# A change to a kernel

A Trainium2 kernel in Tile. Each change is traced through the code before it is run; then its result is given, and at the end why.

## The inputs

From the reference program:

~~~python
D_MODEL = 1024
BATCH = 1
SEQ = 128
DEPTH = 1
DEC_BATCH = 1
DEC_SEQ = 512
PAST_LEN = 128
GRID_W = 64
ML_HEADS = 4
ML_DIM = 1024
ML_HEAD_DIM = ML_DIM // ML_HEADS
SC_DIM = 1024
CONV_W = 3
D_FF = 2816
CHUNK = 128
N_MOD = 9
N_DIR = 2
EPS = 1e-6
Q_OFF = 0
K_OFF = Q_OFF + ML_DIM
V_OFF = K_OFF + ML_DIM
O_OFF = V_OFF + ML_DIM
IG_OFF = O_OFF + ML_DIM
FG_OFF = IG_OFF + N_DIR * ML_HEADS
B_OFF = FG_OFF + N_DIR * ML_HEADS
C_OFF = B_OFF + SC_DIM
X_OFF = C_OFF + SC_DIM
GML_OFF = X_OFF + SC_DIM
GSC_OFF = GML_OFF + D_MODEL
IN_COLS = GSC_OFF + D_MODEL
kernel_name = "hybrid_mlstm_shortconv_diffusion_step"
_drawn_inputs = setup_inputs
def setup_inputs(seed: int = 0) -> dict:
    key = jax.random.key(seed)
    ks = jax.random.split(key, 24)
    f32 = jnp.float32
    D = D_MODEL
    def nrm(k, shape, s):
        return jax.random.normal(k, shape, f32) * s
    fbias = jnp.tile(jnp.linspace(3.0, 6.0, ML_HEADS, dtype=f32), N_DIR)
    return {
        'x_prompt': nrm(ks[0], (BATCH, SEQ, D), 1.0),
        'x_sample': nrm(ks[1], (DEC_BATCH, DEC_SEQ, D), 1.0),
        'state_C': nrm(ks[2], (DEC_BATCH, DEPTH, N_DIR, ML_HEADS, ML_HEAD_DIM, ML_HEAD_DIM), 0.5),
        'state_n': nrm(ks[3], (DEC_BATCH, DEPTH, N_DIR, ML_HEADS, ML_HEAD_DIM), 0.5),
        'state_m': nrm(ks[4], (DEC_BATCH, DEPTH, N_DIR, ML_HEADS), 1.0),
        'c': nrm(ks[5], (DEC_BATCH, D), 1.0),
        'c_ctx': nrm(ks[6], (D,), 1.0),
        'w_mod': nrm(ks[7], (DEPTH, D, N_MOD * D), 0.5 * D ** -0.5),
        'b_mod': nrm(ks[8], (DEPTH, N_MOD * D), 0.02),
        'norm_g': 1.0 + nrm(ks[9], (DEPTH, 3, D), 0.02),
        'ffn1_w1': nrm(ks[10], (DEPTH, D, 2 * D_FF), D ** -0.5),
        'ffn1_w2': nrm(ks[11], (DEPTH, D_FF, D), D_FF ** -0.5),
        'w_in': nrm(ks[12], (DEPTH, D, IN_COLS), D ** -0.5),
        'b_in': nrm(ks[13], (DEPTH, IN_COLS), 0.02).at[:, FG_OFF:B_OFF].add(fbias),
        'conv_w': nrm(ks[14], (DEPTH, CONV_W, SC_DIM), CONV_W ** -0.5),
        'conv_b': nrm(ks[15], (DEPTH, SC_DIM), 0.02),
        'ml_norm': 1.0 + nrm(ks[16], (DEPTH, ML_DIM), 0.02),
        'w_ml_out': nrm(ks[17], (DEPTH, ML_DIM, D), ML_DIM ** -0.5),
        'w_sc_out': nrm(ks[18], (DEPTH, SC_DIM, D), SC_DIM ** -0.5),
        'w_o': nrm(ks[19], (DEPTH, D, D), D ** -0.5),
        'ffn2_w1': nrm(ks[20], (DEPTH, D, 2 * D_FF), D ** -0.5),
        'ffn2_w2': nrm(ks[21], (DEPTH, D_FF, D), D_FF ** -0.5),
        'final_norm': 1.0 + nrm(ks[22], (D,), 0.02),
    }
def setup_inputs(seed=0):
    import zlib
    import numpy as np
    out = dict(_drawn_inputs(seed))
    spreads = {}
    factors = {'state_n': 5.871, 'state_m': 3.057, 'conv_b': 8.0, 'ml_norm': 8.0, 'final_norm': 2.824}
    for name, (base, spread) in spreads.items():
        noise = np.random.default_rng([zlib.crc32(name.encode()), seed]).standard_normal(out[name].shape)
        drawn = base * np.exp(spread * noise) if base else spread * noise
        out[name] = __import__('jax').numpy.asarray(drawn.astype(out[name].dtype))
    for name, factor in factors.items():
        out[name] = (out[name] * factor).astype(out[name].dtype)
    return out
~~~

## The kernel

This version passes the check below. Parts that the changes do not touch are left out, as marked.

~~~python
from contextlib import ExitStack
import concourse.bass as bass
import concourse.tile as tile
from concourse import mybir
from concourse._compat import with_exitstack
F32 = mybir.dt.float32
F32R = mybir.dt.float32r
AF = mybir.ActivationFunctionType
OP = mybir.AluOpType
P = 128
D = 1024
KT = 8
# ... lines 13 to 15 left out
NCH = T // P
DFF = 2816
NFF = DFF // P
NH = 4
# ... lines 20 to 35 left out
def mixer_step(ctx: ExitStack, tc: tile.TileContext, x_prompt, x_sample, state_C, state_n, state_m,
# ... lines 37 to 40 left out
    V, A, G, PE = nc.vector, nc.scalar, nc.gpsimd, nc.tensor
# ... lines 42 to 57 left out
    def split(raw, hi, lo):
        A.copy(hi, raw)
        V.tensor_sub(lo, raw, f32(hi))
# ... lines 61 to 65 left out
    def drain(left=0):
        while len(fill) > left:
            fill.pop(0)["emit"]()
# ... lines 69 to 76 left out
    def cast_more(upto):
        load_more()
        while ptr["cast"] < min(upto, ptr["held"] + OPB, ptr["cap"], len(ops)):
# ... lines 80 to 90 left out
            split(o["ap"], hi[:, :w], lo[:, :w])
# ... lines 92 to 95 left out
    def op():
# ... lines 97 to 101 left out
        return optile.pop(n)
# ... lines 103 to 112 left out
    def run(prog):
        for el in prog:
# ... lines 115 to 132 left out
        for el in prog:
# ... lines 134 to 149 left out
    def step(fn):
        return element([], [], fn)
    def weave(main, extra):
        n, m = len(main), len(extra)
        e = 0
        out = []
        for i, el in enumerate(main):
            el = dict(el, fill=[])
            out.append(el)
            while e < m and e * n < (i + 1) * m:
                if extra[e]["raws"] or out[-1] is not el:
                    out.append(extra[e])
                else:
                    el["fill"].append(extra[e])
                e += 1
        return out + extra[e:]
# ... lines 166 to 171 left out
    def pair_ops(r1=0, r2=1, e1=None):
        e1 = e1 or V
        def total(key, engine, fn, a, b):
            def src(o):
                g = o["group"].setdefault(r1, {})
# ... lines 177 to 193 left out
    ACT_OF = {"A11": "11", "A12": "21", "A22": "T4", "S1": "T1", "S2": "T2", "S3": "T3", "S4": "22"}
    ORDER = ("A11", "S1", "S2", "A12", "S3", "S4", "A22")
    EARLY = ("A11", "A12", "S1", "S2", "S3", "S4", "A22")
    HB = {}
# ... lines 198 to 204 left out
    def flush():
        while late:
            late.pop(0)()
    def relax(left=1):
        while lazy and len(lazy) >= left:
            lazy.pop(0)()
    def pair_steps(order, ev, spare_v):
        S = {}
        def prod(name, ps, start):
            hi, lo = op()
            for kk in range(4):
                three(ps[:, :HT], hi, lo, kk, HB[ACT_OF[name]][kk], start and kk == 0, kk == 3)
        for name in order:
# ... lines 218 to 235 left out
            elif name == "S3":
                prod(name, S["c"], False)
                S["c22"] = t3()
                if spare_v:
# ... lines 240 to 252 left out
    def pair_el(load1, load2, ev, e1=None, spare_v=False):
        po = pair_ops(e1=e1)
        def emit():
            nf = len(fill)
            for i, _ in enumerate(pair_steps(ORDER, ev, spare_v)):
                relax(7 - i)
                drain(nf - nf * (i + 1) // 7)
        return dict(element([load1, load2], [po[name] for name in ORDER], emit), pair=True)
    def tile_ops(nk, t=0):
        out = []
        for k0 in range(0, nk, 4):
            n = min(4, nk - k0) * P
            out.append({"raws": [0], "n": n,
                        "src": (lambda k0, n: lambda o: rtile[o["base"] + t][:, k0 * P:k0 * P + n])(k0, n)})
        return out
    def unit(w, nk, acts, h, ev, points=()):
        ps = big()
        for k in range(nk):
            three(ps[:, :HT], *w[k // 4], k % 4, acts(k, h), k == 0, k == nk - 1)
            if k in points:
                points[k]()
        ev(h, ps[:, :HT])
    def plain_acts(k, h):
        if h == 0:
            return HB["11" if k < 4 else "21"][k % 4]
        return HB["12" if k < 4 else "22"][k % 4]
    def head_el(blocks, chain, work, mid=()):
        pre, nb = len(mid) // 2, len(blocks)
        order = [None] * pre + [0, 1, 2] + [None] * (len(mid) - pre) + list(range(3, nb))
        points = 4 * nb - 6
        at_ = {t: i for i, t in enumerate(order) if t is not None}
        def emit():
            flush()
            n = {"i": 0}
            def take(u, i):
                u["emit"](raw(el["base"] + i))
                rdone.add(el["base"] + i)
                load_more()
            def some(*_):
                n["i"] += 1
                if n["i"] == 3 and soon:
                    soon.pop(0)()
                while len(work) > 0 and n["i"] * total >= points * (total - len(work) + 1):
                    work.pop(0)()
            total = len(work)
            ev = lambda t: lambda h_, ps: blocks[t][1](h_, ps)
            hold()
            for i in range(pre):
                take(mid[i], i)
            w = [[op()] for t in range(3)]
            ps = [big() for t in range(3)]
            for k in range(KT):
                if k == 4:
                    for t in range(3):
# ... lines 307 to 315 stand in the diff
            chain[2]()
            for i in range(pre, len(mid)):
                take(mid[i], 3 + i)
            chain[3]()
            for t in range(3):
                unit(w[t], KT, plain_acts, 1, ev(t), {3: some, 7: some})
                release(2)
            for t in range(3, nb):
                w = [op(), op()]
                unit(w, KT, plain_acts, 0, ev(t), {3: some, 7: some})
                unit(w, KT, plain_acts, 1, ev(t), {3: some, 7: some})
            while work:
                work.pop(0)()
            for f in chain[4:]:
                f()
        loads = [b[0] for b in blocks]
        loads = [u["raws"][0] for u in mid[:pre]] + loads[:3] + [u["raws"][0] for u in mid[pre:]] + loads[3:]
        oa = [dict(tile_ops(KT, at_[t])[i], raws=[at_[t]]) for i in range(2) for t in range(3)]
        ob = [dict(o, raws=[at_[t]]) for t in range(3, nb) for o in tile_ops(KT, at_[t])]
        el = dict(element(loads, oa + ob, emit), calm=True)
        return el
    def blocks_of(p):
        return [(p[i], lambda h, ps, i=i: p[2](i, h, ps)) for i in range(2)]
    def halves_el(loads, nk, acts, ev, after):
        per = (nk + 3) // 4
        def emit():
            flush()
            squares()
            hold()
            ws = []
            for m in range(len(loads)):
                w = [op() for _ in range(per)]
                ws.append(w)
                unit(w, nk, acts, 0, lambda h, ps, m=m: ev(m, h, ps))
                squares()
                after(0, m)
            n = 6 // len(loads)
            at_ = {"i": 0}
            def nxt():
                after(1, at_["i"])
                at_["i"] += 1
            for m in range(len(loads)):
                pts = {nk // 2 - 1: nxt} if n == 2 else {}
# ... lines 359 to 411 left out
    rows = {}
    at = 0
    for name, ap, n in (("ng", norm_g, 24), ("ml", ml_norm, 8), ("cw", conv_w, 24), ("cb", conv_b, 8),
                        ("n0", state_n, 16)):
        G.dma_start(vec[at:at + n, :], dap(ap, 0, [[P, n], [1, P]]))
        rows[name] = at
# ... lines 418 to 450 left out
    def col(name, i):
        return vT[:, rows[name] + i:rows[name] + i + 1]
# ... lines 453 to 553 left out
    def with_units(main, units, spare=0):
# ... lines 555 to 558 left out
        for i, el in enumerate(main):
            el = dict(el, raws=list(el["raws"]), fill=list(el.get("fill", ())))
            now, post = post[:1], post[1:]
            while e < m and e * n < (i + 1) * m:
# ... lines 563 to 565 left out
                for j, fn in enumerate(fns):
# ... lines 567 to 571 left out
                    el["fill"].append(step(go))
                post += [step(f) for f in more]
# ... lines 574 to 577 left out
        return out + [step(lambda: lazy.extend(p["emit"] for p in post))]
    def gain(n, sc, k0=0, nk=KT):
        def f():
            g = vT[:, rows["ng"] + KT * n + k0:rows["ng"] + KT * n + k0 + nk]
            o = gcol[:, n, k0:k0 + nk]
            V.tensor_scalar(o, modT[:, sc, k0:k0 + nk], 1.0, None, op0=OP.add)
            V.tensor_mul(o, o, g[:, :, None].to_broadcast([P, nk, 2]))
        return f
    def half_gate(ch):
        def f():
            V.tensor_scalar(modT[:, ch], modT[:, ch], 0.5, None, op0=OP.mult)
# ... lines 589 to 592 left out
    OPS_H = ("11", "21", "22", "T1", "T2", "T3", "T4")
# ... lines 594 to 599 left out
    def hpair(o):
        return (hpool(o).tile([P, HT], F32R, name="H" + o + "h", bufs=4),
                hpool(o).tile([P, HT], F32R, name="H" + o + "l", bufs=4))
# ... lines 603 to 624 left out
            V.tensor_scalar(dg[:, :c1 - c0], ident[:, c0:c1], rc, None, op0=OP.mult)
            out.append((dg, c1 - c0, dst))
        return out
    def spread(dgs):
        p = aux()
        for dg, n, dst in dgs:
            PE.matmul(p[:, dst:dst + n], ones, dg[:, :n], start=True, stop=True)
        return p
    N = {}
    def scale_x(h, k, rb):
        a, b = HALVES[h]
        t = utile()
        V.tensor_mul(t, X[k][:, a:b], rb[:, :HT])
        N[h, k] = t
    def modulate(h, k, n, sh, engine="A"):
        t = N[h, k]
        for a, b, cd in (((0, P, 1), (P, HT, 0)) if h == 0 else ((0, HT, 0),)):
            sc_, bi_ = gcol[:, n, k, cd:cd + 1], modT[:, sh, k, cd:cd + 1]
            if engine == "A":
                A.activation(t[:, a:b], t[:, a:b], AF.Identity, scale=sc_, bias=bi_)
            else:
                V.tensor_scalar(t[:, a:b], t[:, a:b], sc_, bi_, op0=OP.mult, op1=OP.add)
    def put(o, kk, src):
        HB.setdefault(o, [None] * 4)[kk] = hl = hpair(o)
        split(src, *hl)
    def left_lists(n, sh):
        sc_ = lambda *ks: [lambda k=k: scale_x(0, k, N["rb", 0]) for k in ks]
        md = lambda *ks: [lambda k=k: modulate(0, k, n, sh, "AAV"[k % 3]) for k in ks]
        sp = lambda *ks: [lambda k=k: put("11" if k < 4 else "21", k % 4, N[0, k]) for k in ks]
        return [[stat_fn(0)], [rows_fn(0)] + sc_(0, 1, 2), sc_(3, 4) + md(0, 1), sc_(5, 6) + md(2) + sp(0),
                sc_(7) + md(3, 4) + sp(1, 2), md(5, 6) + sp(3, 4), md(7) + sp(5, 6, 7)]
    def stat_fn(h):
        def f():
            r = stats(h)
            N["dg", h] = diags([(r[:, i:i + 1], 0, P, a - HALVES[h][0]) for i, a in enumerate(PIECES[h])])
        return f
    def rows_fn(h):
        def f():
            N["rb", h] = spread(N["dg", h])
        return f
    def right_chain(n, sh):
        def all_of(*fs):
            def f():
# ... lines 668 to 686 stand in the diff
        def t2(k):
            V.tensor_sub(N["T", k], N[1, k + 4], N["T", k])
        def t3_(k):
            V.tensor_sub(N[1, k], N[1, k + 4], N[1, k])
        def t4(k):
            V.tensor_sub(N["T", k], N[0, k + 4], N["T", k])
        ks = range(4)
        work = [lambda k=k: t1(k) for k in ks] + [lambda k=k: put("T1", k, N["T", k]) for k in ks]
        work += [lambda k=k: t3_(k) for k in ks] + [lambda k=k: put("T3", k, N[1, k]) for k in ks]
# ... lines 696 to 703 stand in the diff
        o = HALVES[h][0]
        for a, b, cd in parts:
            V.scalar_tensor_tensor(X[m][:, o + a:o + b], ps[:, a:b], modT[:, g, m, cd:cd + 1],
                                   X[m][:, o + a:o + b], op0=OP.mult, op1=OP.add)
        if last:
            SQ.append(lambda: square(m, h))
            if "yon" in PO:
                PO["y"](m, h)
    def squares():
        while SQ:
            SQ.pop(0)()
    GROUPS = (6, 6, 6, 4)
    def ffn(w1, w2, g, lists, head_of, e1=None):
        head, els, f0 = [], [], 0
        for size in GROUPS:
            U = {}
            grp = []
            for j in range(size):
                sa = {}
                def ev(mi, h, src, sa=sa, j=j, U=U):
                    if mi == 0:
                        sa[h] = t3()
                        A.activation(sa[h], src, AF.Silu)
                    else:
                        V.tensor_mul(sa[h], src, sa[h])
                        def put_u():
                            U[j, h] = hl = (PO["u"].tile([P, HT], F32R, name="Uh", bufs=12),
                                            PO["u"].tile([P, HT], F32R, name="Ul", bufs=12))
                            split(sa[h], *hl)
                        lazy.append(put_u)
                p = (w_load(w1, 0, KT, (f0 + j) * P, 2 * DFF), w_load(w1, 0, KT, DFF + (f0 + j) * P, 2 * DFF), ev)
                if f0 + j < 3:
                    head.extend(blocks_of(p))
                else:
                    grp.append(pair_el(*p, e1 if f0 == 0 else None))
            acts = lambda k, h, U=U: U[k, h]
            ld = lambda m, f0=f0, size=size: w_load(w2, f0 * P, size, m * P, D)
            last = f0 + size == NFF
            w2s = [plain_el(ld(m), size, acts, lambda h, ps, m=m, last=last: add_x(m, h, ps, g, last))
                   for m in range(KT if not last else 2)]
            w2s[0] = dict(w2s[0], calm=False)
            if last:
                w2s.append(halves_el([ld(m) for m in range(2, KT)], size, acts,
                                     lambda m, h, ps: add_x(m + 2, h, ps, g, True), lists))
            els.append((grp, w2s))
            f0 += size
        return head_of(head), els
    def after_lists(n, sh):
        lists = left_lists(n, sh)
        def after(h, i):
            if h == 1:
# ... lines 755 to 762 stand in the diff
        PO["u"] = PO["u_x"].enter_context(pool("u"))
    open_u()
    early_x = ExitStack()
    early = early_x.enter_context(pool("early", side="right"))
    for k in range(KT):
        X[k] = xp.tile([P, T], F32, name="x", bufs=KT)
    ss = cst.tile([P, NCH], F32, name="ss")
    ssq = cst.tile([P, NCH, 2], F32, name="ssq")
    XI = {}
    def x_load(ch):
        for q in range(2):
            t = XI[ch, q] = ring.tile([P, 512], F32, name=("wh", "wl")[q], bufs=OPB)
            nc.sync.dma_start(t, dap(x_prompt, 512 * q, [[D, P], [1, 512]]) if ch == 0 else
                              dap(x_sample, (ch - 1) * P * D + 512 * q, [[D, P], [1, 512]]))
    def first(ch):
        def f():
            sl = slice(ch * P, (ch + 1) * P)
            for q in range(2):
                p, scr = aux(), aux()
                for k in range(4):
                    PE.transpose(p[:, k * P:(k + 1) * P], XI[ch, q][:, k * P:(k + 1) * P], ident)
                A.activation(scr, XI[ch, q], AF.Square, accum_out=ssq[:, ch, q:q + 1])
                for k in range(4):
                    (A.copy if k == 3 else V.tensor_copy)(X[4 * q + k][:, sl], p[:, k * P:(k + 1) * P])
            V.tensor_add(ss[:, ch:ch + 1], ssq[:, ch, 0:1], ssq[:, ch, 1:2])
        return f
    def first_rows():
        A.activation(ss, ss, AF.Sqrt, scale=1.0 / D, bias=eps)
        V.reciprocal(ss, ss)
        r = lambda ch: ss[:, ch:ch + 1]
        N["dg", 0] = diags([(r(0), 0, P, 0), (r(1), 0, P, P), (r(2), 0, 64, 256)])
        N["dg", 1] = diags([(r(2), 64, P, 0), (r(3), 0, P, 64), (r(4), 0, P, 192)])
    def first_scale(h, k):
        return lambda: scale_x(h, k, N["rb", h])
    def first_mod(h, *ks):
        for k in ks:
            modulate(h, k, 0, SH1, "VA"[k % 2])
    def first_put(h, *ks):
        for k in ks:
            if h == 0:
                put("11" if k < 4 else "21", k % 4, N[0, k])
            elif k < 4:
                HB.setdefault("12", [None] * 4)[k] = hl = hpair("T4")
                split(N[1, k], *hl)
            else:
                put("22", k - 4, N[1, k])
    def first_head(blocks):
# ... lines 810 to 813 left out
        def half_rows(w, col0, k0):
            return lambda t: nc.sync.dma_start(t.rearrange("p (k n) -> p k n", k=4),
                                               dap(w, k0 * P * 2 * DFF + col0, [[2 * DFF, P], [P * 2 * DFF, 4], [1, P]]))
        def two(k0):
            def load(t):
                for i, col0 in enumerate((0, DFF)):
                    half_rows(ffn1_w1, col0, k0)(t[:, 512 * i:512 * i + 512])
# ... lines 821 to 826 left out
        def emit():
# ... lines 828 to 860 left out
            def lower(h, *ks):
                return [lambda: first_mod(h, *ks)] + [lambda k=k: first_put(h, k) for k in ks]
# ... lines 863 to 872 left out
            for ks in ((4, 5), (6, 7)):
                for f in lower(1, *ks):
# ... lines 875 to 886 left out
            def some(*_):
                n["i"] += 1
                while work and n["i"] * total >= 12 * (total - len(work) + 1):
                    work.pop(0)()
# ... lines 891 to 915 left out
    def close_early():
        early_x.close()
        PO["hq"] = ctx.enter_context(pool("hq", side="right"))
    uel = [element([load], [], emit) if i < 5 else step(lambda i=i, emit=emit: emit(EARLY_T["up", i]))
           for i, (load, emit) in enumerate(up)]
    fsc, fsh = [step(f) for f in fsc], [step(f) for f in fsh]
    for ch in range(NCH):
        x_load(ch)
    prog = [step(early_up), step(consts_in)] + [step(first(ch)) for ch in range(NCH)]
    prog += [step(first_rows), uel[0], step(consts_in2), step(rows_fn(0)), step(rows_fn(1))]
    sc_ = [step(first_scale(h, k)) for h, k in [(h, k) for h in (0, 1) for k in range(4)] +
           [(h, k) for h in (0, 1) for k in range(4, 8)]]
    prog += sc_[:3] + uel[1:2] + [step(early_low)] + sc_[3:6] + uel[2:3] + sc_[6:8] + uel[3:4] + fsc[:1] + sc_[8:10]
    prog += uel[4:5] + fsc[1:] + sc_[10:12] + uel[5:6] + sc_[12:14] + uel[6:7] + sc_[14:16] + uel[7:8] + fsh
    prog += [step(gain(0, SC1, 0, 4))]
    ptr["cap"] = 0
    head, els = ffn(ffn1_w1, ffn1_w2, G1, after_lists(1, SHM), first_head, G)
    prog += [head] + with_units(els[0][0], mod_units(G1)) + [step(lambda: relax(0)), step(half_gate(G1))]
# ... lines 934 to 938 left out
    prog.append(step(open_ma))
# ... lines 940 to 943 left out
    prog += with_units(main + w2s[:-1], mod_dve(SHM, (0, 1), ma_wide) + mod_dve(SCM, (0, 1), ma_wide) +
                   mod_dve(SH2, (0,), ma_wide), 2)
    prog += [step(gain(1, SCM)), step(lambda: PO["ma_x"].close()), w2s[-1]]
# ... lines 947 to 977 left out
    def open_h1():
        PO["h1"] = mx.enter_context(pool("h1"))
        PO["rw"] = ExitStack()
        PO["rows"] = PO["rw"].enter_context(pool("rows"))
# ... lines 982 to 985 left out
    def row(name):
        R[name] = PO["rows"].tile([36, T], F32, name="row_" + name)
        return R[name]
    def small(name):
        R[name] = PO["rows"].tile([36, NCH], F32, name="sm_" + name)
# ... lines 991 to 1104 left out
    HD = [dict() for _ in range(NH)]
    def q_pair(h, nm_, off):
        S = HD[h]
        def ev(mi, hf, src):
            col0 = off + h * DH + mi * P
            if hf == 0 or (nm_, mi) not in S:
                if nm_ in "qk":
                    S[nm_, mi] = xp.tile([P, T], F32, name="x", bufs=KT)
                else:
                    S[nm_, mi] = PO["h1"].tile([P, T], F32, name=nm_, bufs=2)
# ... lines 1115 to 1122 left out
    def w_load_(h, ch):
        def f():
            w = HD[h]["w", ch] = PO["h1"].tile([P, 2, P], F32, name="wt", bufs=5)
            G.dma_start(w, dap(nmd[:, :], h * T + ch * P, [[0, P], [32 * T, 2], [1, P]]))
# ... lines 1127 to 1130 left out
        def f():
            w = HD[h]["w", ch]
            for d in range(2):
                A.activation(w[:, d, :], w[:, d, :], AF.Exp, bias=ccol(E_C, ch, d, h))
        return f
    def head_steps(h):
        S = HD[h]
        els = []
        add = lambda *fs: els.append(step(lambda: [f() for f in fs]))
        def begin():
            mp = PO["mlp"]
            S["C"] = [None, None]
            for d in range(2):
                C = S["C"][d] = mp.tile([P, 2, DH + 1], F32, name=f"C{d}")
                G.dma_start(C[:, :, :DH], dap(state_C, (d * NH + h) * DH * DH, [[DH, P], [P * DH, 2], [1, DH]]))
                r0 = rows["n0"] + 8 * d + 2 * h
# ... lines 1147 to 1151 left out
            def f():
                p = aux()
                for dt in range(2):
                    PE.transpose(p[:, dt * P:(dt + 1) * P], S["v", dt][:, ch * P:(ch + 1) * P], ident)
                A.copy(PO["vt"][:, ch, :DH], p[:, :DH])
            return f
        def scores(ch):
            def f():
                sl = slice(ch * P, (ch + 1) * P)
                p = aux()
                for dt in range(2):
                    PE.matmul(p[:, :P], S["k", dt][:, sl], S["q", dt][:, sl], start=(dt == 0), stop=(dt == 1))
                S["p", ch] = PO["mlp"].tile([P, 2, P], F32, name="pt", bufs=NCH)
                V.tensor_mul(S["p", ch], S["w", ch], p[:, None, :P].to_broadcast([P, 2, P]))
            return f
        def k_tok(ch, *dirs):
            def f():
                sl = slice(ch * P, (ch + 1) * P)
                p = aux()
                for dt in range(2):
                    PE.transpose(p[:, dt * P:(dt + 1) * P], S["k", dt][:, sl], ident)
                for d in dirs:
                    kw = S["kw", ch, d] = PO["mlp"].tile([P, DH], F32, name="kw", bufs=3)
                    A.activation(kw, p[:, :DH], AF.Copy, scale=ccol(WK_C, ch, d, h))
            return f
        def num(ch, d):
            def f():
                mp = PO["mlp"]
                sl = slice(ch * P, (ch + 1) * P)
                if ch:
                    p2 = aux()
                    for dt in range(2):
                        PE.matmul(p2[:, :DH + 1], S["q", dt][:, sl], S["C"][d][:, dt, :],
                                  start=(dt == 0), stop=(dt == 1))
                p1 = aux()
                PE.matmul(p1[:, :DH + 1], S["p", ch][:, d, :], PO["vt"][:, ch, :], start=True, stop=True)
                if ch:
                    t2 = mp.tile([P, DH + 1], F32, name="t2", bufs=2)
                    A.activation(t2, p2[:, :DH + 1], AF.Copy, scale=ccol(WI_C, ch, d, h))
                    V.tensor_add(t2, p1[:, :DH + 1], t2)
                    src = t2
                else:
                    src = p1[:, :DH + 1]
                dd = mp.tile([P, 1], F32, name="dd", bufs=4)
                V.tensor_scalar(dd, src[:, DH:DH + 1], -1.0, ccol(EN_C, ch, d, h), op0=OP.mult, op1=OP.max)
                V.tensor_max(dd, src[:, DH:DH + 1], dd)
                V.reciprocal(dd, dd)
                hs = S["hs"][:, ch, :]
                if ch in S["seen"]:
                    V.scalar_tensor_tensor(hs, src[:, :DH], dd, hs, op0=OP.mult, op1=OP.add)
                else:
                    S["seen"].add(ch)
                    V.tensor_scalar(hs, src[:, :DH], dd, None, op0=OP.mult)
            return f
        def upd(ch, d):
            def f():
                kw = S["kw", ch, d]
                C = S["C"][d]
                if not ch:
                    C = PO["mlp"].tile([P, 2, DH + 1], F32, name="Cc")
                for dt in range(2):
                    p = aux()
                    PE.matmul(p[:, :DH + 1], kw[:, dt * P:(dt + 1) * P], PO["vt"][:, ch, :], start=True, stop=True)
                    if ch:
                        V.scalar_tensor_tensor(C[:, dt, :], C[:, dt, :], decB[:, 32 * d + h, ch:ch + 1],
                                               p[:, :DH + 1], op0=OP.mult, op1=OP.add)
                    else:
                        A.copy(C[:, dt, :], p[:, :DH + 1])
                if not ch:
                    G.dma_start(dap(new_C, (d * NH + h) * DH * DH, [[DH, P], [P * DH, 2], [1, DH]]), C[:, :, :DH])
                    G.tensor_copy(nout[:, 8 * d + 2 * h:8 * d + 2 * h + 2], C[:, :, DH])
            return f
        def sq_(ch):
            def f():
                if "ss" not in S:
                    S["ss"] = PO["mlp"].tile([P, NCH], F32, name="hss")
                scr = t3()
                A.activation(scr[:, :DH], S["hs"][:, ch, :], AF.Square, accum_out=S["ss"][:, ch:ch + 1])
            return f
        def rs_begin():
            x = S["ss"]
            w = S["rs"] = PO["mlp"].tile([P, 2, NCH], F32, name="hrs")
# ... lines 1234 to 1237 left out
        def rs_iter():
            x, y, t = S["ss"], S["rs"][:, 0], S["rs"][:, 1]
# ... lines 1240 to 1242 left out
        def hnorm():
            for ch in range(NCH):
                V.tensor_scalar(S["hs"][:, ch, :], S["hs"][:, ch, :], S["rs"][:, 0, ch:ch + 1], None, op0=OP.mult)
        def r_out(dt):
            def f():
                j = 2 * h + dt
                for c0, c1 in ((0, 2), (2, NCH)):
                    p = aux()
                    a, n = c0 * P, (c1 - c0) * P
                    for ch in range(c0, c1):
                        PE.transpose(p[:, ch * P - a:(ch + 1) * P - a], S["hs"][:, ch, dt * P:(dt + 1) * P], ident)
                    o = S["o", dt][:, a:a + n]
                    V.scalar_tensor_tensor(o, p[:, :n], col("ml", j), o, op0=OP.mult, op1=OP.mult)
                G.dma_start(rd[j], S["o", dt])
# ... lines 1257 to 1279 left out
        if h + 1 == NH:
            add(S["tail"].pop(0))
            add(S["tail"].pop(0))
# ... lines 1283 to 1288 left out
    def both(el, f):
        return step(lambda: (el["emit"](), f()))
# ... lines 1291 to 1294 left out
        G.memset(PO["vt"][:, :, DH:], 1.0)
    def close_ml():
        mx.close()
    gd = dr.tile([KT, P, T], F32, name="gd")
    def gml_pair(m):
        def ev(mi, h, src):
            t = t3()
            A.activation(t, src, AF.Sigmoid, bias=bias(GML_OFF + (m + mi) * P))
            G.dma_start(gd[m + mi][:, hsl(h)], t)
        return z_load(GML_OFF + m * P), z_load(GML_OFF + (m + 1) * P), ev
    CV = {}
    def cx_pair(m):
        def ev(mi, h, src):
            if mi == 0:
                CV["c", h] = t = t3()
                A.activation(t, src, AF.Identity, bias=bias(C_OFF + m * P))
                return
            u = CV["c", h]
            V.scalar_tensor_tensor(u, src, bias(X_OFF + m * P), u, op0=OP.add, op1=OP.mult)
            if h == 0:
                CV[m] = xp.tile([P, T], F32, name="x", bufs=KT)
            uc = CV[m][:, hsl(h)]
            w0, w2 = col("cw", m), col("cw", 2 * KT + m)
            def mid():
                A.activation(uc, u, AF.Identity, scale=col("cw", KT + m), bias=col("cb", m))
            def side(o, i, lo, hi, w):
                def f():
                    a, b = (o[:, :, 1:], i[:, :, :-1]) if lo else (o[:, :, :-1], i[:, :, 1:])
                    V.scalar_tensor_tensor(a, b, w, a, op0=OP.mult, op1=OP.add)
                return f
            segs = [(uc, u)] if h else [(uc[:, P:], u[:, P:])]
            segs = [(a.rearrange("p (r w) -> p r w", w=GW), b.rearrange("p (r w) -> p r w", w=GW))
                    for a, b in segs]
            if h == 0:
                segs.append((uc[:, None, :P], u[:, None, :P]))
            lazy.insert(h, mid)
            for o, i in segs:
                lazy.extend([side(o, i, True, False, w0), side(o, i, False, True, w2)])
        return z_load(C_OFF + m * P), z_load(X_OFF + m * P), ev
    h0 = head_q(0)
    chain, work = right_chain(1, SHM)
    prog.append(head_el([(gate_load, gate_ev)] + blocks_of(h0[0]) + blocks_of(h0[1]), chain, work,
                        mod_mid(GM, 0)))
# ... lines 1338 to 1349 stand in the diff
            jobs = [cx_pair(0), o_pair, cx_pair(1)]
        prog += weave([pair_el(*j) for j in jobs], head_steps(h))
    def n_out():
        p = aux()
        PE.transpose(p[:16, :P], nout, ident)
        t = tp.tile([16, P], F32, name="nrow")
        V.tensor_copy(t, p[:16, :P])
        G.dma_start(dap(new_n, 0, [[P, 16], [1, P]]), t)
    m2 = ExitStack()
    def open_m2():
        close_ml()
        PO["b"] = m2.enter_context(pool("b"))
    RB, PB, YB = {}, {}, {}
    def bpair():
        return (PO["b"].tile([P, HT], F32R, name="Bh", bufs=16), PO["b"].tile([P, HT], F32R, name="Bl", bufs=16))
    RT = {}
    def r_load(j):
        def f():
            RT[j] = xp.tile([P, T], F32, name="x", bufs=KT)
            G.dma_start(RT[j], rd[j])
        return f
    def r_in(j):
        def f():
            for h in range(2):
                RB[j, h] = bpair()
                split(RT[j][:, hsl(h)], *RB[j, h])
        return f
    GM_T = {}
    def g_load(m):
        def f():
            GM_T[m] = xp.tile([P, T], F32, name="x", bufs=KT)
            G.dma_start(GM_T[m], gd[m])
        return f
    def ml_ev(m):
        def ev(h, ps):
            t = GM_T[m][:, hsl(h)]
            V.tensor_mul(t, ps, t)
            if h == 1:
                G.dma_start(td[m], GM_T[m])
        return ev
    def bg_pair(m):
        def ev(mi, h, src):
            uc = CV[m + mi][:, hsl(h)]
            V.scalar_tensor_tensor(uc, src, bias(B_OFF + (m + mi) * P), uc, op0=OP.add, op1=OP.mult)
            def put_b():
                PB[m + mi, h] = bpair()
                split(uc, *PB[m + mi, h])
            lazy.append(put_b)
        return z_load(B_OFF + m * P), z_load(B_OFF + (m + 1) * P), ev
    GS = [None] * KT
    def gsc_pair(m):
        def ev(mi, h, src):
            if h == 0:
                GS[m + mi] = xp.tile([P, T], F32, name="x", bufs=KT)
            A.activation(GS[m + mi][:, hsl(h)], src, AF.Sigmoid, bias=bias(GSC_OFF + (m + mi) * P))
        return z_load(GSC_OFF + m * P), z_load(GSC_OFF + (m + 1) * P), ev
    TL = {}
    def t_in(m):
        def f():
            for h in range(2):
                TL[m, h] = t = t3()
                G.dma_start(t, td[m][:, hsl(h)])
        return f
    YO = (("11", "21"), ("T3", "T4"))
    def sc_ev(m):
        def ev(h, ps):
            g = GS[m][:, hsl(h)]
            t = TL[m, h]
            V.tensor_mul(g, ps, g)
            V.tensor_add(t, t, g)
            if h == 0:
                return
            for i in range(2):
                YB[m, i] = hpair(YO[i][m // 4])
                split(TL[m, i], *YB[m, i])
            if m:
                x_in(m - 1)
        return ev
    def x_in(m):
        X[m] = xp.tile([P, T], F32, name="x", bufs=KT)
        G.dma_start(X[m], xd[m])
    def m_wide():
        return [xp.tile([P, T], F32, name="x", bufs=KT)[:, :512]]
    def h_wide():
        return [hpool(o).tile([P, HT], F32, name="H" + o + "h", bufs=4)[:, :256] for o in ("T1", "T2")]
    def open_u2():
        m2.close()
        open_u()
    rs = list(HD[NH - 1]["tail"])
    for j in range(3):
        rs[j] = (lambda f, j: lambda: (f(), r_load(j)()))(rs[j], j)
# ... lines 1441 to 1447 stand in the diff
    prog.append(step(g_load(0)))
    prog += with_units(ml, mod_dve(GM, (1,), m_wide) + mod_dve(SH2, (1,), m_wide))
    for m in range(0, KT, 2):
# ... lines 1451 to 1457 stand in the diff
        sc[m]["fill"] = [step(t_in(m + 1))]
    wo = [plain_el(w_load(w_o, 0, KT, m * P, D), KT, y_acts, lambda h, ps, m=m: add_x(m, h, ps, GM, True))
          for m in range(5)]
    wo[0] = dict(wo[0], first=[lambda: x_in(KT - 1), open_u2])
    prog += with_units(sc + wo, mod_dve(SC2, (0, 1), h_wide) + mod_dve(G2, (1,), h_wide), 1)
    prog += [step(gain(2, SC2))]
    prog.append(halves_el([w_load(w_o, 0, KT, m * P, D) for m in range(5, KT)], KT, y_acts,
                          lambda m, h, ps: add_x(m + 5, h, ps, GM, True), after_lists(2, SH2)))
    FN, YT = [], {}
    def fn_in():
        for q in range(4):
            t = hpool(OPS_H[q]).tile([P, HT], F32, name="H" + OPS_H[q] + "h", bufs=4)
            G.dma_start(t[:, :256], dap(final_norm, q * 256, [[0, P], [1, 256]]))
            FN.append(t)
    def y_part(m, h):
        def f():
            p = aux()
            for i, a in enumerate(PIECES[h]):
                PE.transpose(p[:, i * P:(i + 1) * P], X[m][:, a:a + P], ident)
            q = m // 2
            for i in range(3):
                if m % 2 == 0:
                    YT[h, i, q] = hpool(OPS_H[q]).tile([P, HT], F32,
                                                       name="H" + OPS_H[q] + ("l" if h else "h"), bufs=4)
                V.tensor_mul(YT[h, i, q][:, (m % 2) * P:(m % 2 + 1) * P], p[:, i * P:(i + 1) * P],
                             FN[q][:, (m % 2) * P:(m % 2 + 1) * P])
        return f
    def y_out(h):
        def f():
            r = stats(h)
            for i, a in enumerate(PIECES[h]):
                for q in range(4):
                    t = YT[h, i, q]
                    if q == 3 or (q == 1 and h == 0):
                        A.activation(t[:, :256], t[:, :256], AF.Copy, scale=r[:, i:i + 1])
                    else:
                        V.tensor_scalar(t[:, :256], t[:, :256], r[:, i:i + 1], None, op0=OP.mult)
            for i, a in enumerate(PIECES[h]):
                p0 = 64 if (h, i) == (0, 2) else 0
                p1 = P if (h, i) != (1, 1) else 64
                for q in range(4):
                    n = p1 - p0
                    dst = dap(y_prompt, q * 256, [[D, P], [1, 256]]) if a == 0 else \
                        dap(y_sample, (a + p0 - P) * D + q * 256, [[D, n], [1, 256]])
                    (A if h and q % 2 else nc.sync).dma_start(dst, YT[h, i, q][p0:p1, :256])
        return f
    YQ = []
    def y_after(h, i):
        while len(YQ) > 1:
            YQ.pop(0)()
    def y_rest():
        while YQ:
            YQ.pop(0)()
# ... lines 1511 to 1516 left out
    prog += [head] + els[0][0] + [step(half_gate(G2))]
    for i in range(3):
        prog += els[i][1] + els[i + 1][0]
    prog += [step(fn_in), step(lambda: PO.update(yon=True))] + els[3][1]
    prog += [step(y_rest), step(y_out(1))]
    run(prog)
# ... lines 1523 to 1544 left out
~~~

## The check

Each version is built for the chip and then run in the instruction-level simulator with its race detector on. The run must end, and the outputs must be finite and agree with the reference within bounds. A version can fail by a data race, a semaphore race, a deadlock, NaN or inf, wrong values, a read of memory that it has not written, or a refusal by the build. The simulator fills memory that was never written with NaN and refuses most reads of bytes that still belong to an earlier tile. Tile gives a tile its slot at its first write; tiles of one tag take their slots in the order in which the code first writes them, while other ready work may be reordered; a deadlock over slots is found when the kernel is built. The race detector takes semaphore waits and drains, with what follows from them, as order. Queue order serves between TensorE's matmuls and transposes, except in the row-tile case below; on another engine it does not order a compute instruction's write after an earlier compute instruction's read, whatever the distance. It also counts as data races, when nothing orders them, two engines on one PSUM bank and 32-partition quadrant, reads included; two matmuls from different row tiles of one tiling mode into one bank and quadrant; and two Pool instructions in which different Q7 cores both read or both write the same 16 partitions, the cores being counted from each operand's start partition. A wait on an engine's compute instruction covers its earlier compute instructions. Most reads of SBUF or PSUM bytes last written under another tensor's name are refused, padding included.

## Change 1, to the kernel above

~~~diff
--- before.py
+++ after.py
@@ -307,9 +307,11 @@
                         w[t].append(op())
                 for t in range(3):
                     three(ps[t][:, :HT], *w[t][k // 4], k % 4, plain_acts(k, 0), k == 0, k == KT - 1)
+                if k == 1:
+                    chain[0]()
+                    for f in N.pop("rest"):
+                        f()
                 if k == 3:
-                    chain[0]()
-                if k == 4:
                     chain[1]()
             for t in range(3):
                 ev(t)(0, ps[t][:, :HT])
@@ -668,19 +670,20 @@
                 for x in fs:
                     x()
             return f
-        def scales():
-            for k in range(KT):
-                scale_x(1, k, N["rb", 1])
-        def mods(ks):
-            for k in ks:
-                modulate(1, k, n, sh, "AV"[k % 2])
-        def right(ks):
-            for k in ks:
-                if k < 4:
-                    HB.setdefault("12", [None] * 4)[k] = hl = hpair("T4")
-                    split(N[1, k], *hl)
-                else:
-                    put("22", k - 4, N[1, k])
+        def right(k):
+            if k < 4:
+                HB.setdefault("12", [None] * 4)[k] = hl = hpair("T4")
+                split(N[1, k], *hl)
+            else:
+                put("22", k - 4, N[1, k])
+        def rows(k0, k1):
+            for k in range(k0, k1):
+                if k < KT:
+                    scale_x(1, k, N["rb", 1])
+                if 1 <= k <= KT:
+                    modulate(1, k - 1, n, sh)
+                if k >= 2:
+                    right(k - 2)
         def t1(k):
             N["T", k] = utile()
             V.tensor_sub(N["T", k], N[1, k], N[0, k])
@@ -696,8 +699,7 @@
         work += [lambda k=k: t2(k) for k in ks] + [lambda k=k: put("T2", k, N["T", k]) for k in ks]
         work += [lambda k=k: t4(k) for k in ks]
         last = [lambda k=k: put("T4", k, N["T", k]) for k in ks]
-        chain = [stat_fn(1), all_of(rows_fn(1), scales, lambda: mods(range(4))),
-                 all_of(lambda: mods(range(4, 8)), lambda: right(range(4))), lambda: right(range(4, 8))]
+        chain = [stat_fn(1), all_of(rows_fn(1), lambda: rows(0, 6)), lambda: rows(6, 9), lambda: rows(9, 10)]
         return chain + last, work
     def add_x(m, h, ps, g, last):
         parts = ((0, P, 1), (P, HT, 0)) if h == 0 else ((0, HT, 0),)
@@ -755,8 +757,7 @@
                 for f in lists[i]:
                     f()
                 if i == 5:
-                    for f in lists[6]:
-                        f()
+                    N["rest"] = lists[6]
         return after
     PO["u_x"] = ExitStack()
     def open_u():
@@ -1338,12 +1339,12 @@
     prog += [step(spill_x), step(close_u), step(open_h1)]
     gate, NG = gates(), 38
     h1 = head_q(1)
-    prog += weave([pair_el(*j, spare_v=True) for j in (h0[2], gml_pair(0), h1[0], h1[1])],
+    prog += weave([pair_el(*j, spare_v=True) for j in (h0[2], gml_pair(0), gml_pair(2), h1[0], h1[1])],
                   [step(lambda: next(gate, None))] * NG + [step(open_ml)])
     for h in range(NH):
         o_pair = q_pair(h, "o", O_OFF)
         if h == 0:
-            jobs = [gml_pair(2), h1[2], o_pair]
+            jobs = [gml_pair(4), h1[2], o_pair]
         elif h + 1 < NH:
             jobs = head_q(h + 1) + [o_pair]
         else:
@@ -1441,7 +1442,7 @@
     rs += [n_out, lambda: None, open_m2]
     rs += [lambda j=j: (r_in(j)(), r_load(j + 3)() if j + 3 < KT else None) for j in range(KT)]
     rs = [step(f) for f in rs]
-    prog += weave([pair_el(*gml_pair(m), spare_v=True) for m in (4, 6)], rs)
+    prog += weave([pair_el(*j, spare_v=True) for j in (gml_pair(6), gsc_pair(0))], rs)
     ml = [plain_el(w_load(w_ml_out, 0, KT, m * P, D), KT, lambda k, h: RB[k, h], ml_ev(m)) for m in range(KT)]
     for m in range(KT):
         ml[m]["fill"] = [step(g_load(m + 1))] if m + 1 < KT else []
@@ -1451,7 +1452,7 @@
         if m:
             prog += [pair_el(*cx_pair(m), G), pair_el(*cx_pair(m + 1), G)]
         prog.append(pair_el(*bg_pair(m), G, spare_v=True))
-    prog += weave([pair_el(*gsc_pair(m)) for m in range(0, KT, 2)], [step(lambda: None)] * 3 + [step(t_in(0))])
+    prog += weave([pair_el(*gsc_pair(m)) for m in range(2, KT, 2)], [step(lambda: None)] * 3 + [step(t_in(0))])
     y_acts = lambda k, h: YB[k, h]
     sc = [plain_el(w_load(w_sc_out, 0, KT, m * P, D), KT, lambda k, h: PB[k, h], sc_ev(m)) for m in range(KT)]
     for m in range(KT - 1):
~~~

### Trace

1. Hunks in order.
   - `head_el`: `chain[0]()` moves from k == 3 to k == 1, followed by every function of `N.pop("rest")`; `chain[1]()` moves from k == 4 to k == 3.
   - `right_chain`: `scales`, `mods` and `right(ks)` become a skewed `rows(k0, k1)`; all modulates of h = 1 use the default engine "A". Tags: utile, "HT4h/l", "H22h/l", and the aux PSUM tile `N["rb", 1]`.
   - `chain`: entries are now stat, rows 0..5, rows 6..8, row 9.
   - `after_lists`: list 6 is stored in `N["rest"]` instead of being run.
   - Jobs: `gml_pair(2)` goes to the first weave, `gml_pair(4)` to head 0, `gml_pair(6)` and `gsc_pair(0)` to the last weave; the later gsc loop starts at 2. Tag "x" of `xp` (8 slots) is touched.

2. Is every chunk of list 6 ready before use? `left_lists` ends with `md(7) + sp(5, 6, 7)`. That is modulate(0,7), then puts of `N[0,5..7]` into `HB["21"][1..3]`. List 4 scales k = 7, and list 5 modulates 5, 6 and puts 3, 4. In the head, k = 0..3 read `HB["11"]`, all put by list 5. k = 4 reads `HB["21"][0]`, put(4) in list 5. k = 5, 6, 7 read `HB["21"][1..3]`, and these Python entries are replaced at k == 1. The matmuls at k = 5 therefore name the new tiles, closed by `if k == 1:` coming before `plain_acts(5, 0)`.

3. Is "rest" always set when popped, and always popped? `nxt` calls `after(1, at_["i"])` with `n = 6 // len(loads)`. With 6 loads n is 1; with 3 loads (m = 5..7) n is 2. The index reaches 5 in both, as the old list 6 required. `after_lists` is used with (1, SHM) and (2, SH2). The mixer head pops the first. The ffn2 head is in lines 1511 to 1516, left out; `right_chain(n, sh)` and its four-entry chain fit only `head_el` among the printed consumers. `first_head` sets and needs no "rest", and the last ffn uses its own after function.

4. Can moving `stat_fn(1)` to k == 1 read squares not yet emitted? Between k == 1 and k == 3 the old loop contained only `three` calls, and none of them pops `SQ`. Whatever the statistics read was emitted before the loop, so the same data is named.

5. Run `rows` by hand.
   - rows(0, 6): k = 0 scales 0. k = 1 scales 1 and modulates 0. k = 2 scales 2, modulates 1, right(0). k = 5 scales 5, modulates 4, right(3).
   - rows(6, 9): k = 6 scales 6, modulates 5, right(4). k = 7 scales 7, modulates 6, right(5). k = 8 modulates 7, right(6).
   - rows(9, 10): k = 9 gives right(7) only.

   Each of 0..7 gets scale, modulate and right once, in that order. `HB["12"]` and `HB["22"]` are complete after `chain[3]()`, ahead of the first `unit(w[t], KT, plain_acts, 1, ...)`. t1 and t3_ run from `some`, later still, so t3_'s in-place change of `N[1,k]` follows right(k).

6. Are the slots of "HT4" and "H21" free at the new, earlier place? In phase 2, `YO` puts `YB[4..7, 0]` in "21" and `YB[4..7, 1]` in "T4". The "21" tiles are read by h = 0 units, which end before any list runs; the deferred puts come later still. The "T4" tiles are read by h = 1 units of `halves_el`, all emitted before `head_el`. In phase 1 their last readers are the ffn1 pairs. The final `put("T4")` stays in `chain[4:]`, after the readers of `HB["12"]`. Utile first writes keep the order N[0], N[1], T.

7. Does the longer life of `N["rb", 1]` block aux? It now spans `ev(t)(0, ...)` because scales 6 and 7 sit in `chain[2]`. The aux count and `gate_ev` are left out. Printed code holds `N["rb", 0]` and `N["rb", 1]` together across several steps in the start, and `num` holds p2 and p1 together, so at least two aux tiles coexist. One held rb leaves at least one more for an evacuation, and scales 6 and 7 need nothing from later. No cycle shows.

8. Operand legality: `modulate` on engine A uses SBUF `gcol` and `modT` columns as [P,1] scale and bias, as the even k did. `scale_x` on V has one PSUM input, `rb`; the PSUM page allows a VectorE instruction at most one tensor input from PSUM, and X is in SBUF. Both hold.

9. gml coverage: m = 0, 2 in the first weave, 4 in head 0, 6 in the last. All eight `gd[m]` are written before `g_load(0)`. Tile tracks the DRAM tile, so the load waits.

10. First weave: five pairs against 39 extras. At i = 4, `e * 5 < 5 * 39` admits all 39, so `open_ml` is still inside it and the head loop follows. The order of h0 and h1 tiles in "x" (4 + 4) is kept; gml takes only t3.

11. Can `gsc_pair(0)` evaluate h = 1 first under `spare_v=True`, leaving `GS[m + mi]` as None? Lines 240 to 252 are left out. `q_pair` allocates on `hf == 0` unconditionally, and `h1[0]` runs with `spare_v=True` in the passing version. Were h = 1 first, the second allocation would drop its data. Hence h = 0 comes first, and the `if h == 0` in gsc is met.

12. Does the early GS pair overfill the eight "x" slots?
   - Last weave: CV[0], CV[1], three RT (r_load(j + 3) follows r_in(j)), GS[0], GS[1]: 7.
   - ml: CV 2, GS 2, GM_T[m] and GM_T[m + 1], which makes 6, leaving 2 for `m_wide`. Each call takes one tile; how many wide tiles overlap depends on `mod_dve`, left out. One live tile gives 7, two give 8.
   - cx/bg: at cx_pair(4), CV 2..5 at most, plus GS 2: 6. The put_b closures are popped by `relax(7 - i)` within the same pair or the next.
   - gsc_pair(2): CV[6], CV[7], GS[0..3]: 6. Then GS[0..7]: 8, as before, and `x_in(m - 1)` comes after GS[m - 1] is read.

13. Could slots rotate strictly, so a long-held GS[0] blocks? CV[0] and CV[1] are held in the passing kernel across eight RT and eight GM_T first writes, so the pool hands out any free slot. GS[0] is held the same way.

14. Does `gsc_pair(0)` find its inputs? It reads HB operands, not replaced before the `sc` elements; GS lies in `xp`, not in the pools closed by `open_m2`. `sc_ev(0)` reads `GS[0]` under the same name, written by the early pair.

15. Weighing: nothing printed fails. The riskiest new access is the head's read of `HB["21"][1..3]` at k = 5..7, closed by the pop of "rest" at k == 1. The main residual danger is a slot deadlock on "x" during ml if three wide tiles overlap, a count that rests on unprinted lines. The forecast is that the version passes, with deadlock as the likeliest alternative.

Verdict before the run: it passes the check (chance of passing: 80 in 100).

### Result

The version passed the check. It also gave the right result on a Trainium2 chip.

## Why change 1 passed

A near version produced NaN or inf:

~~~text
NonfiniteError: gd_179 has 81920 nan elements, 100%
~~~

From that version to this one (the hunks that bear on the fault; 4 others are left out):

~~~diff
--- before.py
+++ after.py
@@ -1339,10 +1340,10 @@
     gate, NG = gates(), 38
     h1 = head_q(1)
-    prog += weave([pair_el(*j, spare_v=True) for j in (h0[2], gml_pair(0), h1[0], h1[1])],
+    prog += weave([pair_el(*j, spare_v=True) for j in (h0[2], gml_pair(0), gml_pair(2), h1[0], h1[1])],
                   [step(lambda: next(gate, None))] * NG + [step(open_ml)])
     for h in range(NH):
         o_pair = q_pair(h, "o", O_OFF)
         if h == 0:
-            jobs = [gml_pair(2), h1[2], o_pair]
+            jobs = [gml_pair(4), h1[2], o_pair]
         elif h + 1 < NH:
             jobs = head_q(h + 1) + [o_pair]
~~~

The easiest place to break was the split of the eight sigmoid gates over the schedule. `gml_pair(m)` writes `gd[m]` and `gd[m + 1]`, and `ml` later reads all eight through `g_load(m)`. The last weave now holds only `gml_pair(6)` beside `gsc_pair(0)`, so pairs 0, 2 and 4 must all have been placed earlier.

The passing version does this with `gml_pair(2)` in the first weave and `jobs = [gml_pair(4), h1[2], o_pair]` for head 0.

The near version already had the shortened last weave but kept `gml_pair(0)` first and `gml_pair(2)` in head 0. `gml_pair(4)` therefore stood nowhere, and `gd[4]` and `gd[5]` had no writer. Its message fits: 81920 = 128 × 640 is one `[P, T]` slice of `gd`, wholly NaN. The slice is likely `gd[4]`, the first of the two that `g_load` reaches; the message names `gd_179` but no index.

The deciding rule comes from the code: every slice read needs a writer. The check's statement that unwritten memory is filled with NaN explains the symptom. In the kernel before the change, `for m in (4, 6)` supplied both pairs.

The trace in hindsight. The forecast was right. Step 9 decided it: pairs 0, 2, 4 and 6 each write two slices, which gives eight, and that is exactly the coverage the near version lacked. Step 15 nevertheless ranked the `HB["21"]` reads and the "x" slots as the main risks and left the gate count out. 

Step 3 rested in part on the left-out remainder of `halves_el`, step 7 on the unseen aux count, step 11 on the unseen end of `pair_steps`, and step 12 on `mod_dve`. The pass settles the doubt about "x" slots for this version, since the build found no deadlock; how many wide tiles overlap remains unprinted.

To carry over. When paired jobs that fill a DRAM tile are moved between schedule lists, list every index across all the lists and match it against the later loop that loads each slice; one dropped pair leaves unwritten slices.
